# A change to a kernel

A Trainium2 kernel in raw Bass for eight cores. Each change is traced through the code before it is run; then its result is given, and at the end why.

## The inputs

From the reference program:

~~~python
D_MODEL = 1024
BATCH = 16
SEQ = 2048
DEPTH = 2
HEAD_DIM = 64
ROPE_THETA = 10000.0
BLOCK = 128
NORM_EPS = 1e-6
NEG_INF = -1e30
DA_HEADS = D_MODEL // (2 * HEAD_DIM)
DA_QK = DA_HEADS * 2 * HEAD_DIM
DA_V = DA_HEADS * 2 * HEAD_DIM
WINDOW = 128
SW_HEADS = D_MODEL // HEAD_DIM
SW_KV_HEADS = 4
SW_GROUP = SW_HEADS // SW_KV_HEADS
FFN_HIDDEN = ((8 * D_MODEL // 3 + 255) // 256) * 256
N_A = DEPTH // 2
N_B = DEPTH - N_A
def setup_inputs(seed: int = 0) -> dict:
    key = jax.random.key(seed)
    ks = jax.random.split(key, 24)
    f32 = jnp.float32
    def w(k, shape, fan_in):
        return jax.random.normal(k, shape, f32) * (fan_in ** -0.5)
    def gain(k, shape):
        return 1.0 + 0.02 * jax.random.normal(k, shape, f32)
    x = jax.random.normal(ks[0], (BATCH, SEQ, D_MODEL), f32)
    offset = jax.random.randint(ks[1], (BATCH, 1), 0, 4096, dtype=jnp.int32)
    positions = jnp.arange(SEQ, dtype=jnp.int32)[None, :] + offset
    return {
        'x': x,
        'positions': positions,
        'attn_norm': gain(ks[2], (DEPTH, D_MODEL)),
        'ffn_norm': gain(ks[3], (DEPTH, D_MODEL)),
        'w_gate_up': w(ks[4], (DEPTH, D_MODEL, 2 * FFN_HIDDEN), D_MODEL),
        'w_down': w(ks[5], (DEPTH, FFN_HIDDEN, D_MODEL), FFN_HIDDEN),
        'da_w_qkv': w(ks[6], (N_A, D_MODEL, 2 * DA_QK + DA_V), D_MODEL),
        'da_q_norm': gain(ks[7], (N_A, 2, HEAD_DIM)),
        'da_k_norm': gain(ks[8], (N_A, 2, HEAD_DIM)),
        'da_lambda': 0.1 * jax.random.normal(ks[9], (N_A, 4, HEAD_DIM), f32),
        'da_subln': gain(ks[10], (N_A, 2 * HEAD_DIM)),
        'da_w_o': w(ks[11], (N_A, DA_V, D_MODEL), DA_V),
        'kv_norm': gain(ks[12], (D_MODEL,)),
        'w_kv': w(ks[13], (D_MODEL, 2 * SW_KV_HEADS * HEAD_DIM), D_MODEL),
        'k_norm': gain(ks[14], (HEAD_DIM,)),
        'sw_w_q': w(ks[15], (N_B, D_MODEL, SW_HEADS * HEAD_DIM), D_MODEL),
        'sw_q_norm': gain(ks[16], (N_B, HEAD_DIM)),
        'sw_sinks': 0.5 * jax.random.normal(ks[17], (N_B, SW_HEADS), f32),
        'sw_w_o': w(ks[18], (N_B, SW_HEADS * HEAD_DIM, D_MODEL), SW_HEADS * HEAD_DIM),
    }
~~~

## The kernel

This version passes the check below. Parts that the changes do not touch are left out, as marked.

~~~python
import math
from contextlib import ExitStack
import numpy as np
import concourse.bass as bass
import concourse.mybir as mybir
from concourse.bass_utils import run_bass_kernel_spmd
F32 = mybir.dt.float32
BF16 = mybir.dt.bfloat16
I32 = mybir.dt.int32
ALU = mybir.AluOpType
AF = mybir.ActivationFunctionType
AX = mybir.AxisListType
D = 1024
S_LEN = 2048
NSEQ = 2
T = 512
NST = 4
NMT = S_LEN // T
NT = NSEQ * NMT
HID = 2816
NHC = 22
NDN = 11
EPS = 1e-6
NRING = 5
NX = 12
NSTG = 4
LAMBDA_INIT = 0.8 - 0.6 * math.exp(-0.3 * 0)
P_AN0, P_AN1, P_FN0, P_FN1, P_KVN = 0, 8, 16, 24, 32
P_QN0, P_KN0, P_SUB, P_KN1, P_QN1 = 40, 41, 42, 43, 44
P_SINK = 45
P_LAM = 61
P_INVF = 61 + 256
NPC = P_INVF + 1
C_ID, C_MCUR, C_MPREV, C_BONES, C_OMEAN, C_RPERM = 0, 128, 256, 384, 512, 640
NCC = 768
SLABS = ["qk%d" % n for n in range(8)] + ["v0_%d_%d" % (hf, q) for hf in range(2) for q in range(2)]
SLABS += ["wo0_%d" % n for n in range(4)] + ["gu0_%d" % i for i in range(NHC)] + ["dn0_%d" % k for k in range(NDN)]
SLABS += ["k1"] + ["q1_%d" % n for n in range(4)] + ["v1"] + ["wo1_%d" % n for n in range(4)]
SLABS += ["gu1_%d" % i for i in range(NHC)] + ["dn1_%d" % k for k in range(NDN)]
NSLAB = len(SLABS)
SLAB_ID = {s: i for i, s in enumerate(SLABS)}
def layers(s):
    return s < NT, s >= 1
def job_order(s):
    l0, l1 = layers(s)
    a = [(0, j) for j in range(16 if s == 0 else 8)] if l0 else []
    b = [(1, j) for j in range(10)] if l1 else []
    if l0 and l1:
        out = a[:5] + b[:5] + a[5:6] + b[5:8] + a[6:7] + b[8:] + a[7:]
    else:
        out = a + b
    return out, [(2, j) for j in range(8, 16)] if s + 1 < NT else []
NZ = [len(job_order(s)[0]) for s in range(NT + 1)]
JOBS = [job_order(s)[0] + job_order(s)[1] for s in range(NT + 1)]
JB = [sum(len(j) for j in JOBS[:s]) for s in range(NT + 2)]
def job_tile(s, k):
    return s + (0, -1, 1)[JOBS[s][k][0]]
def raw_banks():
    bank, before, held = [], [], {}
    for s in range(NT + 1):
        for k in range(len(JOBS[s])):
            n = JB[s] + k
            b = (0, 1, 4, 2)[k % 4] if k < NZ[s] else n % 2
            bank.append(b)
            before.append(held.get(b))
            held[b] = n
    return bank, before
RAW, RAW_BEFORE = raw_banks()
STAT = (2, 1, 7, 7)
def n_values(s):
    l0, l1 = layers(s)
    return (4 if l1 else 0) + (8 if l0 else 0)
VB = [sum(n_values(q) for q in range(s)) for s in range(NT + 2)]
def swa_units(mt):
    units = []
    for st in range(NST):
        blks = [(st * 128, st, C_MPREV)] if 4 * mt + st > 0 else []
        blks.append((128 + st * 128, st + 1, C_MCUR))
        for g in range(2):
            for bi, blk in enumerate(blks):
                units.append((st, g, bi == 0, bi == len(blks) - 1) + blk)
    return units
def att_steps(u):
    return [(h, j) for h in range(8) for j in range(4 * (u % NMT) + 4)]
def prob_bases():
    bw, ba, n = [], [], 0
    for s in range(NT + 1):
        l0, l1 = layers(s)
        bw.append(n)
        n += len(swa_units((s - 1) % NMT)) if l1 else 0
        ba.append(n)
        n += len(att_steps(s)) if l0 else 0
    return bw, ba
PBW, PBA = prob_bases()
def norm_order():
    order = [(0, 0)]
    for s in range(NT + 1):
        l0, l1 = layers(s)
        order += [(3, s - 1)] if l1 else []
        if l0:
            order += [(1, s)] + ([(0, s + 1)] if s + 1 < NT else []) + [(2, s)]
    return {k: i for i, k in enumerate(order)}
def mask_counts():
    out, n = [], 0
    for s in range(NT + 1):
        l0, l1 = layers(s)
        for _ in swa_units((s - 1) % NMT) if l1 else []:
            n += 1
            out.append((n, True))
        for h, j in att_steps(s) if l0 else []:
            diag = j >= 4 * (s % NMT)
            n += int(diag)
            out.append((n, diag))
    return out
def front_steps(s):
    return {NMT - 1: 47}.get(s % NMT, 18) if all(layers(s)) else 0
def score_banks():
    banks, free, held = [], [], {}
    for s in range(NT + 1):
        l0, l1 = layers(s)
        pairs = [(5, 6)] * len(swa_units((s - 1) % NMT)) if l1 else []
        if l0:
            n = front_steps(s)
            pairs += [(5, 6)] * n + [((5, 6), (7, 5), (6, 7))[k % 3] for k in range(len(att_steps(s)) - n)]
        for p in pairs:
            banks.append(p)
            free.append(tuple(held.get(b, 0) for b in p))
            for half, b in enumerate(p):
                held[b] = 2 * len(banks) - 1 + half
    return banks, free
SBANK, SFREE = score_banks()
MASKED = mask_counts()
NORD = norm_order()
COST = {"raw": 0.87, "bon": 0.22, "rot": 0.22, "sS": 0.22, "sAV": 0.48, "S": 0.22, "AV": 0.48, "t1": 0.35, "t0": 0.35, "ss": 0.22,
        "wo1": 0.87, "g1": 0.87, "u1": 0.87, "wo0": 1.73, "dn1": 2.4, "dn0": 2.4, "nm": 0.7, "g0": 1.73, "u0": 1.73}
def cost(it):
    if it[0] == "gap":
        return it[1]
    if it[0] == "vv":
        return 0.87
    return COST.get(it[0], 0.0)
def weave(a, b):
    ta, tb = sum(map(cost, a)) or 1.0, sum(map(cost, b)) or 1.0
    out, i, j, ca, cb = [], 0, 0, 0.0, 0.0
    while i < len(a) or j < len(b):
        if j == len(b) or (i < len(a) and ca / ta <= cb / tb):
            ca += cost(a[i])
            out.append(a[i])
            i += 1
        else:
            cb += cost(b[j])
            out.append(b[j])
            j += 1
    return [it for it in out if it[0] != "gap"]
def norm_items(k, done_with_sums):
    return done_with_sums + [("rst", k)] + [("nm", k, c) for c in range(8)]
def late_values(s):
    return [("vv", 1, v, hf) for v in (6, 7) for hf in range(2)] if all(layers(s)) else []
def z_items(s):
    l0, l1 = layers(s)
    n = NZ[s]
    vals = ([("vv", 0, st, 0) for st in range(NST)] if l1 else []) + ([("vv", 1, v, hf) for v in range(8) for hf in range(2)] if l0 else [])
    out = []
    chunks = [("nm", 2, c) for c in range(8)]
    if l1 and not l0:
        out += [("ss", 2, 7), ("rst", 2)] + chunks
    for k in range(n + 3):
        if k < n:
            out += [("raw", k, 0), ("raw", k, 1)]
        if 0 <= k - 1 < n:
            out.append(("bon", k - 1))
        if l0 and l1:
            if k == 0:
                out += [("ss", 2, 7), ("rst", 2)]
            if 1 <= k < 4:
                out += chunks[3 * k - 3:3 * k]
        if k >= n and vals:
            out.append(vals.pop(0))
        if 0 <= k - 3 < n:
            out.append(("rot", k - 3))
        if k >= n and vals:
            out.append(vals.pop(0))
    late = len(late_values(s))
    out, vals = out + vals[:3], vals[3:len(vals) - late]
    units = []
    if l1:
        nu = len(swa_units((s - 1) % NMT))
        for k in range(nu + 2):
            if k < nu:
                units.append(("sS", k, 0))
            if 0 <= k - 1 < nu:
                units.append(("smk", k - 1))
            if k >= 2:
                units.append(("sAV", k - 2))
            if k < nu:
                units.append(("sS", k, 1))
    return out + weave(units, vals) + ([("halo",)] if l1 else [])
def x_items(s):
    l0, l1 = layers(s)
    att, dense, up = [], [], []
    if l0:
        steps = att_steps(s)
        for k in range(len(steps) + 2):
            whole = k >= front_steps(s)
            if k < len(steps):
                att += [("S", k, 0), ("S", k, 1)] if whole else [("S", k, 0)]
            if 0 <= k - 1 < len(steps) and steps[k - 1][1] >= 4 * (s % NMT):
                att.append(("mk", k - 1))
            if k >= 2:
                h, j = steps[k - 2]
                if j == 0 and h > 0:
                    att.append(("gap", 0.8))
                att.append(("AV", k - 2))
                if j == 1 and h % 2 == 0 and h > 0:
                    att.append(("tail", h // 2 - 1))
            if k < len(steps) and not whole:
                att.append(("S", k, 1))
            if k < 2:
                att += late_values(s)[2 * k:2 * k + 2]
    if l1:
        dense += [("gap", 1.0)] + [("t1", st) for st in range(NST)] + [("gap", 2.0)]
        for o in range(8):
            dense.append(("wo1", o, 0))
            if o > 0:
                dense.append(("ss", 3, o - 1))
            dense += [("wo1", o, 1), ("sq", 3, o)]
        dense += norm_items(3, [("gap", 2.5), ("ss", 3, 7), ("gap", 2.0)])
        for i in range(NHC):
            up += [("g1", i, 0), ("g1", i, 1), ("u1", i, 0), ("u1", i, 1)]
    m = 1 + max((att.index(it) for it in late_values(s)), default=-1)
    n = att.index(("S", front_steps(s), 0)) if att else 0
    return att[:m] + weave(att[m:n], dense) + weave(att[n:], up)
def y_items(s):
    l0, l1 = layers(s)
    nxt = s + 1 < NT
    a, b = [], []
    if l1:
        for o in range(8):
            b += [("dn1", o, 0), ("dn1", o, 1), ("xo", o)]
            if o < 4 and l0:
                b.append(("xr", 4 + o))
    if l0:
        if not l1:
            a += [("xr", 4 + o) for o in range(4)]
        a += [("gap", 6.0), ("tail", 3), ("gap", 5.0)] + [("t0", st) for st in range(NST)] + [("gap", 4.0)]
        for o in range(8):
            a.append(("wo0", o))
            if o > 0:
                a.append(("ss", 1, o - 1))
            a.append(("sq", 1, o))
        a += [("gap", 1.0)] + norm_items(1, [("ss", 1, 7)]) + [("gap", 2.0)]
        if nxt:
            a[a.index(("t0", 3)) + 1:a.index(("t0", 3)) + 1] = [("pos",)] + [("xs", c) for c in range(4)]
    out = weave(a, b)
    if not l0:
        return out
    early = []
    for i in range(NHC):
        early.append(("g0", i))
        if nxt:
# ... lines 261 to 267 left out
        if nxt:
            if 2 <= i < 6:
                early += [("ss", 0, 2 * (i - 2)), ("ss", 0, 2 * (i - 2) + 1)]
            if i == 5:
                early.append(("rst", 0))
            if 6 <= i < 10:
                early += [("nm", 0, 2 * (i - 6)), ("nm", 0, 2 * (i - 6) + 1)]
# ... lines 275 to 278 left out
    for o in range(8):
        late += [("dn0", o, 0), ("dn0", o, 1)]
        if o > 0:
            late.append(("ss", 2, o - 1))
        late.append(("sq", 2, o))
    keys = []
    for k in range(NZ[s], len(JOBS[s]), 2):
        keys += [("raw", k, 0), ("raw", k, 1), ("gap", 2.5), ("bon", k), ("raw", k + 1, 0), ("raw", k + 1, 1), ("gap", 2.5), ("bon", k + 1)]
        keys += [("gap", 4.5), ("rot", k), ("gap", 4.5), ("rot", k + 1), ("gap", 4.5)]
    return out + weave(keys, late)
PROLOGUE = [("xl", c) for c in range(4)] + [("xs", c) for c in range(4)] + [("pos",)] + [("tab", k) for k in range(18)]
for _c in range(8):
    PROLOGUE += [("sq", 0, _c), ("ss", 0, _c)]
PROLOGUE += [("cast", 0), ("cast", 1), ("rst", 0)] + [("nm", 0, c) for c in range(8)] + [("cast", n) for n in range(2, NRING)]
ITEMS = [z_items(s) + x_items(s) + y_items(s) for s in range(NT + 1)]
def item_slabs(s, it):
    kind = it[0]
# ... lines 296 to 302 left out
    if kind in ("wo0", "wo1"):
        return [(s, "%s_%d" % (kind, it[1] // 2))]
    if kind in ("g0", "u0", "g1", "u1"):
        return [(s, "gu%s_%d" % (kind[1], it[1]))]
    if kind in ("dn0", "dn1"):
# ... lines 308 to 310 left out
def load_order():
    order = []
    for s in range(NT + 1):
        for it in ITEMS[s]:
            order += [k for k in item_slabs(s, it) if k not in order[-400:]]
    return order
LOADS = load_order()
LOAD_ID = {k: n for n, k in enumerate(LOADS)}
CASTS = [name for s, name in LOADS if s == (0 if name in SLABS[:SLAB_ID["k1"]] else 1)]
CAST_ID = {name: m for m, name in enumerate(CASTS)}
FIRST_L1 = SLAB_ID["k1"]
def is_cast(n):
    s, name = LOADS[n]
    return s == (0 if SLAB_ID[name] < FIRST_L1 else 1)
# ... lines 325 to 327 left out
        for i, it in enumerate(ITEMS[s]):
# ... lines 329 to 338 left out
CAST_AT = cast_places()
SLAB_GAIN = {"k1": P_KVN, "v1": P_KVN}
SLAB_GAIN.update(("q1_%d" % n, P_AN1) for n in range(4))
def build_program():
# ... lines 343 to 345 left out
    dr["x"] = nc.dram_tensor("x", [NT, 128, 8, T], F32, kind="ExternalInput").ap()
    dr["pos"] = nc.dram_tensor("pos", [NSEQ, S_LEN], I32, kind="ExternalInput").ap()
    dr["w"] = nc.dram_tensor("w", [NSLAB, 128, 2048], F32, kind="ExternalInput").ap()
    dr["params"] = nc.dram_tensor("params", [128, NPC], F32, kind="ExternalInput").ap()
    dr["consts"] = nc.dram_tensor("consts", [128, NCC], F32, kind="ExternalInput").ap()
    out_d = nc.dram_tensor("out", [NT, 128, 8, T], F32, kind="ExternalOutput").ap()
    wscr = nc.dram_tensor("wscr", [NSLAB, 128, 2048], BF16).ap()
    def sb(name, shape, dt):
        return es.enter_context(nc.sbuf_tensor(name, shape, dt))
    def sem(name):
        return es.enter_context(nc.semaphore(name))
# ... lines 357 to 359 left out
    hA = sb("hA", [128, 8, T], BF16)
# ... lines 361 to 363 left out
    hid = sb("hid", [128, NHC, T], BF16)
# ... lines 365 to 367 left out
    PT = [sb("PT%d" % i, [128, 1024], BF16) for i in range(3)]
# ... lines 369 to 372 left out
    gate = [sb("gate%d" % i, [128, T], F32) for i in range(2)]
# ... lines 374 to 393 left out
    ps = es.enter_context(nc.psum_tensor("ps", [128, 8 * 512], F32))
# ... lines 395 to 414 left out
    a_v, a_p, a_oln, a_ors, a_par, a_cw = sem("a_v"), sem("a_p"), sem("a_oln"), sem("a_ors"), sem("a_par"), sem("a_cw")
    a_tr = [sem("a_tr0"), sem("a_tr1")]
    a_sg = [sem("a_sg0"), sem("a_sg1")]
# ... lines 418 to 422 left out
    d_sg1, d_cw, d_mask = sem("d_sg1"), sem("d_cw"), sem("d_mask")
    d_hid = [sem("d_hid0"), sem("d_hid1")]
    g_init, g_t1, g_rope, g_halo = sem("g_init"), sem("g_t1"), sem("g_rope"), sem("g_halo")
    def bank(b, c0=0, n=512):
        return ps[:, b * 512 + c0: b * 512 + c0 + n]
    def cc(off, n=128):
        return cbf[:, off:off + n]
    def slab_view(n, stride):
        return ring[n % NRING][:].rearrange("p (kc n) -> p kc n", n=stride)
    def xc(t, c):
        return xb[:, (8 * t + c) % NX, :]
    def x_loads(t, c):
        return sum(1 for q in range(t + 1) for k in range(8) if (8 * q + k) % NX == (8 * t + c) % NX)
    def x_ready(t, c):
        return x_in[(8 * t + c) % NX], 16 * x_loads(t, c)
    def x_free(t, c):
        n = x_loads(t, c) - 1
        return (x_out[(8 * t + c) % NX], 16 * n) if n else None
# ... lines 441 to 450 left out
        l1 = s >= 1
# ... lines 452 to 473 left out
    def rot_bank(s, k):
        return 5 + (JB[s] + k) % 2 if k < NZ[s] else 2
    def rope_done(n):
        return (d_rope, (n + 1) // 2), (g_rope, n // 2)
    def rot_free(n):
        return (d_rope, (n + 1) // 2) if n % 2 else (d_t2, n)
    def rope_row(s, k):
        l, j = JOBS[s][k]
        if l == 1:
            return K1T[:, j, 128:640] if j < 2 else q1T[:, j - 2, :]
        tok0 = (job_tile(s, k) % NMT) * T
        return hC[:, j, :] if j < 8 else KT0[:, j - 8, tok0:tok0 + T]
    def halo_count(t):
        return 2 * (t - t // NMT)
    def pe_program(pe):
        arrived = set()
        def weights(s, name):
            n = LOAD_ID[(s, name)]
            if n not in arrived:
                arrived.add(n)
                if is_cast(n):
                    pe.wait_ge(a_cw, CAST_ID[name] + 1)
                    pe.wait_ge(d_cw, CAST_ID[name] + 1)
                else:
                    pe.wait_ge(ring_in[n % NRING], in_value[n])
            return n
        def project(s, name, colo, act, b, kcs=range(8), h_in=None):
            sv = slab_view(weights(s, name), 256)
            for kc in kcs:
                if h_in:
                    pe.wait_ge(h_in[0], h_in[1] + kc + 1)
                mm = pe.matmul(bank(b), lhsT=sv[:, kc, colo:colo + 128], rhs=act[:, kc, :], start=(kc == 0), stop=(kc == 7))
            return mm
        def stats(t, k, c):
            n = 8 * NORD[(k, t)] + c
            pe.wait_ge(a_sq, n + 1)
            pe.matmul(bank(STAT[k]), lhsT=cc(C_OMEAN), rhs=sqn[n % 2][:], start=(c == 0), stop=(c == 7)).then_inc(p_ss, 1)
        def raw(s, k, half):
            n = JB[s] + k
            l, j = JOBS[s][k]
            b = RAW[n]
            if half == 0:
                if RAW_BEFORE[n] is not None:
                    pe.wait_ge(d_qn, RAW_BEFORE[n] + 1)
                if k < 4 and s > 0:
                    if b == 4:
                        pe.wait_ge(d_res[0], 16 * s - 1)
                    elif b == 2:
                        pe.wait_ge(*rot_free(JB[s]))
                if k == NZ[s] and s > 0:
                    pe.wait_ge(d_res[1], 16 * s)
                if l != 1 and (k == 0 or k == NZ[s]):
                    pe.wait_ge(d_h[0], 8 * (job_tile(s, k) + 1))
            kcs = range(4 * half, 4 * half + 4)
            if l != 1:
                mm = project(s + l // 2, "qk%d" % (j // 2), (j % 2) * 128, hA, b, kcs)
            elif j < 2:
                mm = project(s, "k1", j * 128, hB, b, kcs, h_in=(d_h[2], 8 * (s - 1)) if j == 0 else None)
            else:
                mm = project(s, "q1_%d" % ((j - 2) // 2), (j % 2) * 128, hB, b, kcs)
            if half:
                mm.then_inc(p_raw, 1)
        def bones(s, k):
            n = JB[s] + k
            pe.wait_ge(a_qsq, n + 1)
            if n >= 1:
                pe.wait_ge(a_qln, n)
            pe.matmul(bank(3), lhsT=cc(C_BONES), rhs=sqj[n % 2][:], start=True, stop=True).then_inc(p_bon, 1)
        def rotate(s, k):
            n = JB[s] + k
            pe.wait_ge(d_qn, n + 1)
            b = rot_bank(s, k)
            if k >= NZ[s]:
                if n >= 1:
                    pe.wait_ge(*rot_free(n))
            elif n >= 2:
                pe.wait_ge(*rot_free(n - 1))
                if k < 2 and b == 5 and s > 0:
                    pe.wait_ge(d_res[0], 16 * s)
            pe.matmul(bank(b), lhsT=cc(C_RPERM), rhs=qnb[n % 3][:], start=True, stop=True).then_inc(p_rot, 1)
        def values(s, l0, i, half):
            v = i + (4 if l0 and s >= 1 else 0)
            b = (7, 0, 1)[v % 3]
            if half == 0:
                if v >= 3:
                    pe.wait_ge(a_v, VB[s] + v - 2)
                elif v > 0:
                    last = max(n for n in range(JB[s], JB[s] + NZ[s]) if RAW[n] == b)
                    pe.wait_ge(d_qn, last + 1)
            if l0:
                sv = slab_view(weights(s, "v0_%d_%d" % (i // 4, half)), 512)
                st = i % 4
                for kc in range(4):
                    mm = pe.matmul(bank(b), lhsT=hA[:, 4 * half + kc, st * 128:(st + 1) * 128], rhs=sv[:, kc, :],
                                   start=(half == 0 and kc == 0), stop=(half == 1 and kc == 3))
                if half:
                    mm.then_inc(p_v, 1)
            else:
                sv = slab_view(weights(s, "v1"), 256)
                for kc in range(8):
                    mm = pe.matmul(bank(b, 0, 256), lhsT=hB[:, kc, i * 128:(i + 1) * 128], rhs=sv[:, kc, 0:256],
                                   start=(kc == 0), stop=(kc == 7))
                mm.then_inc(p_v, 1)
        def window_scores(s, ui, half):
            step = PBW[s] + ui
            st, g, first, last, kc0, vblk, moff = swa_units((s - 1) % NMT)[ui]
            if ui == 0 and half == 0:
                for w in rope_done(JB[s] + max(JOBS[s].index((1, j)) for j in range(10)) + 1):
                    pe.wait_ge(*w)
                for n in (JB[s] + NZ[s] - 1, JB[s] + NZ[s]):
                    pe.wait_ge(*rot_free(n))
                if (s - 1) % NMT > 0:
                    pe.wait_ge(g_halo, halo_count(s - 1))
            if SFREE[step][half]:
                pe.wait_ge(a_p, SFREE[step][half])
            p0 = 64 * half
            pe.matmul(bank(SBANK[step][half]).rearrange("p (a b) -> p a b", a=4), lhsT=K1T[p0:p0 + 64, g, kc0:kc0 + 128],
                      rhs=q1T[p0:p0 + 64, 4 * g:4 * g + 4, st * 128:(st + 1) * 128], start=True, stop=True,
                      tile_position=(p0, 0)).then_inc(p_sc, 1)
        def window_values(s, ui):
            step = PBW[s] + ui
            st, g, first, last, kc0, vblk, moff = swa_units((s - 1) % NMT)[ui]
            pt = PT[step % 3]
            pe.wait_ge(d_mask, MASKED[step][0])
            if ui == 0:
                pe.wait_ge(a_v, VB[s] + 4)
                pe.wait_ge(d_qn, JB[s] + NZ[s])
            for half in range(2):
                for i in range(4):
                    hd = 4 * (2 * g + half) + i
                    b, q = divmod(hd, 6)
                    if first and q == 0 and 4 * (s - 1) + st > 0:
                        pe.wait_ge(d_ob1, 3 * (4 * (s - 1) + st - 1) + b + 1)
                    p0 = half * 512 + i * 128
                    mm = pe.matmul(bank(2 + b, q * 68, 65), lhsT=pt[:, p0:p0 + 128], rhs=V1[:, vblk, 2 * g + half, 0:65],
                                   start=first and q == 0, stop=last, skip_group_check=True)
            mm.then_inc(p_av, 1)
        def scores(u, k, half):
            mt = u % NMT
            h, j = att_steps(u)[k]
            step = PBA[u] + k
            st0 = max(0, j - 4 * mt)
            N = (NST - st0) * 128
            if k == 0 and half == 0:
                for w in rope_done(JB[u] + NZ[u]):
                    pe.wait_ge(*w)
            if SFREE[step][half]:
                pe.wait_ge(a_p, SFREE[step][half])
            if k == front_steps(u) + 1 and half == 0:
                pe.wait_ge(a_v, VB[u + 1])
                if u > 0:
                    pe.wait_ge(d_h[3], 8 * u)
            p0 = 64 * half
            pe.matmul(bank(SBANK[step][half], 0, N), lhsT=KT0[p0:p0 + 64, h, j * 128:(j + 1) * 128], rhs=hC[p0:p0 + 64, h, st0 * 128:T],
                      start=True, stop=True, tile_position=(p0, 0)).then_inc(p_sc, 1)
        def attend(u, k):
            mt = u % NMT
            h, j = att_steps(u)[k]
            step = PBA[u] + k
            st0 = max(0, j - 4 * mt)
            pt = PT[step % 3]
            if MASKED[step][1]:
                pe.wait_ge(d_mask, MASKED[step][0])
            elif k + 2 >= len(att_steps(u)):
                pe.wait_ge(a_p, 2 * step + 2)
            if k == 0:
                pe.wait_ge(a_v, VB[u + 1] - len(late_values(u)) // 2)
            if (h, j) == (4, 0):
                pe.wait_ge(a_v, VB[u + 1])
# ... lines 643 to 647 left out
            for b in range(3):
# ... lines 649 to 651 left out
                for st, c in groups:
                    p0 = c * 512 + (st - st0) * 128
                    q = st if b < 2 else c
                    mm = pe.matmul(bank(2 + b, q * 129, 129), lhsT=pt[:, p0:p0 + 128], rhs=V0[:, j, h, 0:129],
                                   start=(j == 0 and q == 0), stop=(j == 4 * mt + st), skip_group_check=True)
            mm.then_inc(p_av, 1)
        def transposes(t, l, st):
            if l == 0:
# ... lines 660 to 669 left out
            for c in range(8):
                mm = pe.transpose(out=pb[:, c * 128:(c + 1) * 128], in_=ob[:, st, c * 128:(c + 1) * 128], identity=cc(C_ID))
            mm.then_inc(p_tr[l], 1)
        def out_proj(s, l, o, kcs):
            t = s - l
            if o == 0 and kcs[0] == 0:
                pe.wait_ge(a_tr[l], 4 * t + 4)
            if o >= 2 and kcs[0] == 0:
                pe.wait_ge(d_res[l], 16 * t + o - 1)
            mm = project(s, "wo%d_%d" % (l, o // 2), (o % 2) * 128, hB, (2 if l == 0 else 0) + o % 2, kcs)
            if kcs[-1] == 7:
                mm.then_inc(p_wo[l], 1)
        def gate_up0(u, i, up):
            n = NHC * u + i
            if i >= 2:
                if up:
                    pe.wait_ge(d_hid[0], n - 1)
                else:
                    pe.wait_ge(a_sg[0], n - 1)
            elif up and i == 1 and u > 0:
                pe.wait_ge(d_res[1], 16 * u)
            mm = project(u, "gu0_%d" % i, 128 * up, hC, 4 + 2 * (i % 2) + up, h_in=(d_h[1], 8 * u) if i == 0 and not up else None)
            mm.then_inc(p_u[0] if up else p_g[0], 1)
        def gate_up1(s, i, up, half):
            t = s - 1
            q = 2 * i + up
            if half == 0 and i > 0:
                pe.wait_ge(d_hid[1] if up else d_sg1, NHC * t + i)
            mm = project(s, "gu1_%d" % i, 128 * up, hA, up, range(4 * half, 4 * half + 4),
                         h_in=(d_h[3], 8 * t) if q == 0 else None)
            if half:
                mm.then_inc(p_u[1] if up else p_g[1], 1)
        def down(s, l, o, half):
            t = s - l
            if half == 0:
                if o == 0 and l == 1 and t + 1 < NT:
                    pe.wait_ge(a_p, 2 * PBW[s + 1])
                if o == 0:
                    pe.wait_ge(d_hid[l], NHC * t + NHC - 1)
                elif o == 1:
                    pe.wait_ge(d_hid[l], NHC * t + NHC)
                else:
                    pe.wait_ge(d_res[l], 16 * t + 8 + o - 1)
            for kc in range(11 * half, 11 * half + 11):
                k, i = divmod(o * NHC + kc, 16)
                if o == 0 and kc == NHC - 1:
                    pe.wait_ge(d_hid[l], NHC * t + NHC)
                n = weights(s, "dn%d_%d" % (l, k))
                mm = pe.matmul(bank((4 + o % 2, (7, 0)[o % 2])[l]), lhsT=slab_view(n, 128)[:, i, :], rhs=hid[:, kc, :],
                               start=(kc == 0), stop=(kc == NHC - 1))
                if i == 15 and k < NDN - 1:
                    mm.then_inc(p_dsl[l], 1)
            if half:
                mm.then_inc(p_dn[l], 1)
        def do(s, it):
            kind = it[0]
            if kind == "raw":
                raw(s, it[1], it[2])
            elif kind == "bon":
                bones(s, it[1])
            elif kind == "rot":
                rotate(s, it[1])
            elif kind == "vv":
                values(s, it[1], it[2], it[3])
            elif kind == "sS":
                window_scores(s, it[1], it[2])
            elif kind == "sAV":
                window_values(s, it[1])
            elif kind == "S":
                scores(s, it[1], it[2])
            elif kind == "AV":
                attend(s, it[1])
            elif kind == "t1":
                transposes(s - 1, 1, it[1])
            elif kind == "t0":
                transposes(s, 0, it[1])
            elif kind == "wo1":
                out_proj(s, 1, it[1], range(4 * it[2], 4 * it[2] + 4))
            elif kind == "wo0":
                out_proj(s, 0, it[1], range(8))
            elif kind == "g0" or kind == "u0":
                gate_up0(s, it[1], int(kind == "u0"))
            elif kind == "g1" or kind == "u1":
                gate_up1(s, it[1], int(kind == "u1"), it[2])
            elif kind == "dn0":
                down(s, 0, it[1], it[2])
            elif kind == "dn1":
                down(s, 1, it[1], it[2])
        pe.wait_ge(cbf_in, 16)
        pe.wait_ge(g_init, 4)
        for it in PROLOGUE:
            if it[0] == "ss":
                stats(0, 0, it[2])
        for s in range(NT + 1):
            zs = len(z_items(s))
            for n, it in enumerate(ITEMS[s]):
                if it[0] == "ss":
                    k = it[1]
                    t = {0: s + 1, 1: s, 2: s - 1 if n < zs else s, 3: s - 1}[k]
# ... lines 769 to 771 left out
    def act_program(act):
        def square(t, k, c):
# ... lines 774 to 785 left out
            if n >= 2:
                act.wait_ge(p_ss, n - 1)
            act.activation(out=sqn[n % 2][:], in_=src, func=AF.Square).then_inc(a_sq, 1)
        def recip_root(t, k):
            m = NORD[(k, t)]
            act.wait_ge(p_ss, 8 * m + 8)
            if m > 0:
                act.wait_ge(a_rst, m)
            act.activation(out=rn[:], in_=bank(STAT[k]), func=AF.Ln, bias=epsb[:, 0:1], scale=1.0).then_inc(a_ln, 1)
            act.wait_ge(a_ln, m + 1)
            act.activation(out=bank(STAT[k]), in_=rn[:], func=AF.Exp, scale=-0.5).then_inc(a_rst, 1)
        def job_square(n):
            act.wait_ge(p_raw, n + 1)
            act.activation(out=sqj[n % 2][:], in_=bank(RAW[n]), func=AF.Square).then_inc(a_qsq, 1)
        def job_root(n):
            r = rj[n % 2]
            act.wait_ge(p_bon, n + 1)
            if n >= 2:
                act.wait_ge(d_qn, n - 1)
            act.activation(out=r[:], in_=bank(3), func=AF.Ln, bias=epsb[:, 0:1], scale=1.0).then_inc(a_qln, 1)
            act.wait_ge(a_qln, n + 1)
            act.activation(out=r[:], in_=r[:], func=AF.Exp, scale=-0.5).then_inc(a_qrs, 1)
        def values(s, l0, i):
            v = i + (4 if l0 and s >= 1 else 0)
            b = (7, 0, 1)[v % 3]
            act.wait_ge(p_v, VB[s] + v + 1)
            if l0:
                j, hf = 4 * (s % NMT) + i % 4, i // 4
                act.activation(out=V0[:, j, 4 * hf:4 * hf + 4, 0:128], in_=bank(b).rearrange("p (h e) -> p h e", h=4), func=AF.Copy).then_inc(a_v, 1)
            else:
                if i == 0 and (s - 1) % NMT > 0:
                    act.wait_ge(g_halo, halo_count(s - 1))
                act.activation(out=V1[:, 1 + i, :, 0:64], in_=bank(b, 0, 256).rearrange("p (g d) -> p g d", g=4), func=AF.Copy).then_inc(a_v, 1)
        def probs(step, half, N):
            act.wait_ge(p_sc, 2 * step + half + 1)
            if step >= 3 and half == 0:
                act.wait_ge(p_av, step - 2)
            act.activation(out=PT[step % 3][:, 512 * half:512 * half + N], in_=bank(SBANK[step][half], 0, N), func=AF.Exp, scale=0.125).then_inc(a_p, 1)
        def tail(u, k):
            n = 4 * u + k
            r = ssq[n % 2]
            act.wait_ge(d_ssq, 2 * n + 2)
            act.activation(out=r[:], in_=r[:], func=AF.Ln, bias=eps128[:, 0:1], scale=1.0).then_inc(a_oln, 1)
            act.wait_ge(a_oln, n + 1)
            act.activation(out=r[:], in_=r[:], func=AF.Exp, scale=-0.5).then_inc(a_ors, 1)
        def transposed(t, l, st):
            act.wait_ge(p_tr[l], 4 * t + st + 1)
            dst = hB[:, :, st * 128:(st + 1) * 128]
            src = bank((5 if l == 0 else 0) + st % 2).bitcast(BF16).rearrange("p (c t) -> p c t", c=8)
            if l == 0:
                act.activation(out=dst, in_=src, func=AF.Copy, scale=subg[:, 0:1]).then_inc(a_tr[0], 1)
            else:
                act.activation(out=dst, in_=src, func=AF.Copy).then_inc(a_tr[1], 1)
        def gate0(u, i):
            n = NHC * u + i
            act.wait_ge(p_g[0], n + 1)
            if i >= 2:
                act.wait_ge(d_hid[0], n - 1)
            act.activation(out=sgb[:, i % 2, :], in_=bank(4 + 2 * (i % 2)), func=AF.Silu).then_inc(a_sg[0], 1)
        def gate1(t, i):
            n = NHC * t + i
            act.wait_ge(p_g[1], n + 1)
            if i >= 2:
                act.wait_ge(d_hid[1], n - 1)
            act.activation(out=gate[i % 2][:], in_=bank(0), func=AF.Tanh, scale=0.5).then_inc(a_sg[1], 1)
        def table(t, k):
            if k == 9 or k == 17:
                act.wait_ge(d_tab, 18 * t + k + 1)
                dst = sinT if k == 9 else cosT
                act.activation(out=dst[t % 2][:], in_=t2[0][:], func=AF.Sin, scale=float(2 * np.pi)).then_inc(a_sin, 1)
        def cast(n):
            m, name = CAST_ID[LOADS[n][1]], LOADS[n][1]
            act.wait_ge(w_in[m % NSTG], 16 * (m // NSTG + 1))
            if n >= NRING:
                act.wait_ge(*freed(n - NRING))
                if is_cast(n - NRING):
                    act.wait_ge(ring_out[n % NRING], out_value[n - NRING])
            if name in SLAB_GAIN:
                for kc in range(4):
                    g = SLAB_GAIN[name] + kc
                    last = act.activation(out=ring[n % NRING][:, kc * 256:kc * 256 + 256],
                                          in_=wst[m % NSTG][:, kc // 2, kc % 2 * 256:kc % 2 * 256 + 256], func=AF.Copy, scale=prm[:, g:g + 1])
                last.then_inc(a_cw, 1)
            else:
                act.activation(out=ring[n % NRING][:, 0:1024].rearrange("p (a n) -> p a n", a=2), in_=wst[m % NSTG][:, 0:2, :],
                               func=AF.Copy).then_inc(a_cw, 1)
        act.wait_ge(d_par, 2)
        act.activation(out=lam2[:], in_=lam2[:], func=AF.Exp).then_inc(a_par, 1)
        act.activation(out=esink[:], in_=prm[:, P_SINK:P_SINK + 16], func=AF.Exp).then_inc(a_par, 1)
        act.wait_ge(g_init, 4)
        act.wait_ge(d_par, 5)
        for it in PROLOGUE:
# ... lines 878 to 881 left out
            elif it[0] == "sq":
                square(0, 0, it[2])
            elif it[0] == "rst":
                recip_root(0, 0)
        for s in range(NT + 1):
            zs = len(z_items(s))
            for n, it in enumerate(ITEMS[s]):
                kind = it[0]
                if kind in ("sq", "rst"):
                    t = {0: s + 1, 1: s, 2: s - 1 if n < zs else s, 3: s - 1}[it[1]]
                    if kind == "sq":
                        square(t, it[1], it[2])
                    else:
                        recip_root(t, it[1])
                elif kind == "raw" and it[2] == 1:
                    job_square(JB[s] + it[1])
                elif kind == "bon":
# ... lines 899 to 903 left out
                elif kind == "S":
                    h, j = att_steps(s)[it[1]]
                    probs(PBA[s] + it[1], it[2], (NST - max(0, j - 4 * (s % NMT))) * 128)
                elif kind == "tail":
                    tail(s, it[1])
# ... lines 909 to 920 left out
    def dve_program(dve):
        def table(t, k):
            n = 18 * t
            ta, tb, ti = t1[0], t2[0], t1[1][:].bitcast(I32)
            if k == 0:
                dve.wait_ge(pos_in, 16 * (t + 1))
                dve.tensor_copy(out=ta[:], in_=ti).then_inc(d_tab, 1)
                return
            dve.wait_ge(d_tab, n + k)
            if k == 1:
                dve.tensor_scalar(out=ta[:], in0=ta[:], scalar1=prm[:, P_INVF:P_INVF + 1], scalar2=float(1.0 / (2 * np.pi)),
                                  op0=ALU.mult, op1=ALU.mult).then_inc(d_tab, 1)
                return
            q, i = divmod(k - 2, 8)
            dst = (sinT if q == 0 else cosT)[t % 2]
            if i == 0:
                if q == 1:
                    dve.wait_ge(a_sin, 2 * t + 1)
                dve.tensor_scalar(out=tb[:], in0=ta[:], scalar1=0.25 * q, scalar2=None, op0=ALU.add).then_inc(d_tab, 1)
            elif i == 1:
                dve.tensor_copy(out=ti, in_=tb[:]).then_inc(d_tab, 1)
            elif i == 2:
                dve.tensor_copy(out=dst[:], in_=ti).then_inc(d_tab, 1)
            elif i == 3 or i == 5:
                dve.tensor_tensor(out=tb[:], in0=tb[:], in1=dst[:], op=ALU.subtract).then_inc(d_tab, 1)
            elif i == 4:
                dve.tensor_single_scalar(out=dst[:], in_=tb[:], scalar=0.5, op=ALU.is_gt).then_inc(d_tab, 1)
            elif i == 6:
                dve.tensor_single_scalar(out=dst[:], in_=tb[:], scalar=-0.5, op=ALU.is_lt).then_inc(d_tab, 1)
            else:
                dve.tensor_tensor(out=tb[:], in0=tb[:], in1=dst[:], op=ALU.add).then_inc(d_tab, 1)
        def norm(t, k, c):
            if c == 0:
                dve.wait_ge(a_rst, NORD[(k, t)] + 1)
            dst = {0: hA, 1: hC, 2: hB, 3: hA}[k]
            src = stage[:, c - 4, :] if k == 0 and c >= 4 else xc(t, c)
            if k == 2:
                dve.tensor_tensor(out=dst[:, c, :], in0=src, in1=bank(STAT[k]), op=ALU.mult).then_inc(d_h[k], 1)
                return
            gcol = {0: P_AN0, 1: P_FN0, 3: P_FN1}[k]
            dve.scalar_tensor_tensor(out=dst[:, c, :], in0=src, scalar=prm[:, gcol + c:gcol + c + 1], in1=bank(STAT[k]),
                                     op0=ALU.mult, op1=ALU.mult).then_inc(d_h[k], 1)
        def job_norm(s, k):
            n = JB[s] + k
            l, j = JOBS[s][k]
            gcol = (P_QN0 if j < 8 else P_KN0) if l != 1 else (P_KN1 if j < 2 else P_QN1)
            dve.wait_ge(a_qrs, n + 1)
            if n >= 3:
                dve.wait_ge(p_rot, n - 2)
                dve.wait_ge(g_t1, n - 2)
            dve.scalar_tensor_tensor(out=qnb[n % 3][:], in0=bank(RAW[n]), scalar=prm[:, gcol:gcol + 1], in1=rj[n % 2][:],
                                     op0=ALU.mult, op1=ALU.mult).then_inc(d_qn, 1)
# ... lines 973 to 1000 left out
        def window_values(s, ui):
            st, g, first, last = swa_units((s - 1) % NMT)[ui][:4]
            if last:
                dve.wait_ge(p_av, PBW[s] + ui + 1)
                if g == 0:
                    window_out(s - 1, st, 0)
                else:
                    window_out(s - 1, st, 1)
                    window_out(s - 1, st, 2)
        def mask(step, moff, nq):
            pt = PT[step % 3][:].rearrange("p (c q n) -> p c q n", c=2, n=128)[:, :, 0:nq, :]
            dve.wait_ge(a_p, 2 * step + 2)
            dve.tensor_tensor(out=pt, in0=pt, in1=cc(moff).unsqueeze(1).unsqueeze(1).to_broadcast([128, 2, nq, 128]),
                              op=ALU.mult).then_inc(d_mask, 1)
        psa = ps[:, 2 * 512:4 * 512].rearrange("p (c n) -> p c n", c=2)[:, :, 0:387].rearrange("p c (s e) -> p c s e", e=129)
        psb = bank(4, 0, 258).rearrange("p (c e) -> p c e", e=129)
        def head_out(u, k):
            h, j = att_steps(u)[k]
            if j < 4 * (u % NMT) + 3:
                return
            n = 8 * u + h
# ... lines 1022 to 1045 left out
        def tail(u, k):
            m = 4 * u + k
            dve.wait_ge(a_ors, m + 1)
            if k == 0 and u > 0:
                dve.wait_ge(p_tr[1], 4 * u)
            for i in range(2):
                n = 2 * m + i
                h = 2 * k + i
                dve.tensor_tensor(out=ob[:, :, h * 128:(h + 1) * 128], in0=eo[n % 3],
                                  in1=ssq[m % 2][:, i, :].unsqueeze(2).to_broadcast([128, 4, 128]), op=ALU.mult).then_inc(d_ob, 1)
        def residual(t, l, part, o):
            if l == 0 and part == 0:
                dve.wait_ge(*x_ready(t, o))
            dve.wait_ge((p_dn if part else p_wo)[l], 8 * t + o + 1)
            b = ((2, 0), (4, 7))[part][l] + (o % 2 if l == 0 or part == 0 else -7 * (o % 2))
            dve.tensor_tensor(out=xc(t, o), in0=xc(t, o), in1=bank(b), op=ALU.add).then_inc(d_res[l], 1)
        def gate1(t, i):
            n = NHC * t + i
            dve.wait_ge(a_sg[1], n + 1)
            dve.scalar_tensor_tensor(out=gate[i % 2][:], in0=gate[i % 2][:], scalar=1.0, in1=bank(0),
                                     op0=ALU.add, op1=ALU.mult).then_inc(d_sg1, 1)
        def up1(t, i):
            n = NHC * t + i
            dve.wait_ge(p_u[1], n + 1)
            dve.wait_ge(d_sg1, n + 1)
            dve.scalar_tensor_tensor(out=hid[:, i, :], in0=gate[i % 2][:], scalar=0.5, in1=bank(1),
                                     op0=ALU.mult, op1=ALU.mult).then_inc(d_hid[1], 1)
        def up0(u, i):
            n = NHC * u + i
            dve.wait_ge(p_u[0], n + 1)
            dve.wait_ge(a_sg[0], n + 1)
            dve.tensor_tensor(out=hid[:, i, :], in0=sgb[:, i % 2, :], in1=bank(5 + 2 * (i % 2)), op=ALU.mult).then_inc(d_hid[0], 1)
        def cast(n):
            m, name = CAST_ID[LOADS[n][1]], LOADS[n][1]
            dve.wait_ge(w_in[m % NSTG], 16 * (m // NSTG + 1))
            if n >= NRING:
                dve.wait_ge(*freed(n - NRING))
                if is_cast(n - NRING):
                    dve.wait_ge(ring_out[n % NRING], out_value[n - NRING])
            dst, src = ring[n % NRING][:, 1024:2048], wst[m % NSTG][:, 2:4, :]
            if name in SLAB_GAIN:
                g = SLAB_GAIN[name] + 4
                dve.tensor_tensor(out=dst.rearrange("p (a k n) -> p a k n", a=2, k=2), in0=src.rearrange("p a (k n) -> p a k n", k=2),
                                  in1=prm[:, g:g + 4].rearrange("p (a k) -> p a k", a=2).unsqueeze(3).to_broadcast([128, 2, 2, 256]),
# ... lines 1090 to 1105 left out
        for it in PROLOGUE:
# ... lines 1107 to 1112 left out
        for s in range(NT + 1):
            for n, it in enumerate(ITEMS[s]):
# ... lines 1115 to 1117 left out
                elif kind == "bon":
                    if it[1] in (0, NZ[s]):
                        dve.wait_ge(a_sin, 2 * min(s + (2 if it[1] else 1), NT))
                    job_norm(s, it[1])
# ... lines 1122 to 1125 left out
                elif kind == "smk":
                    mask(PBW[s] + it[1], swa_units((s - 1) % NMT)[it[1]][6], 4)
                elif kind == "mk":
                    mask(PBA[s] + it[1], C_MCUR, 1)
# ... lines 1130 to 1151 left out
    def pool_program(pool):
        def job_cos(s, k):
            n = JB[s] + k
            l, j = JOBS[s][k]
            pool.wait_ge(d_qn, n + 1)
            if n >= 2:
                pool.wait_ge(*((g_rope, n // 2) if n % 2 else (d_rope, n // 2)))
            pool.tensor_tensor(out=t1[n % 2][:], in0=qnb[n % 3][:], in1=cosT[job_tile(s, k) % 2][:], op=ALU.mult).then_inc(g_t1, 1)
        def job_sum(s, k):
            n = JB[s] + k
            if n % 2:
                pool.wait_ge(d_t2, n + 1)
                pool.wait_ge(g_t1, n + 1)
                pool.tensor_tensor(out=rope_row(s, k), in0=t1[1][:], in1=t2[1][:], op=ALU.add).then_inc(g_rope, 1)
        def halo(t):
            if t % NMT < NMT - 1:
                pool.wait_ge(p_av, PBW[t + 1] + len(swa_units(t % NMT)))
                pool.tensor_copy(out=K1T[:, :, 0:128], in_=K1T[:, :, 512:640]).then_inc(g_halo, 1)
                pool.tensor_copy(out=V1[:, 0, :, 0:64], in_=V1[:, 4, :, 0:64]).then_inc(g_halo, 1)
        def x_in_place(t, c):
            if x_free(t, c):
                pool.wait_ge(*x_free(t, c))
            pool.dma_start(out=xc(t, c), in_=dr["x"][t][:, c, :]).then_inc(x_in[(8 * t + c) % NX], 16)
        def x_staged(t, i):
            if t > 0:
                pool.wait_ge(p_tr[0], 4 * t)
            pool.dma_start(out=stage[:, i, :], in_=dr["x"][t][:, 4 + i, :]).then_inc(st_in[i], 16)
        def positions(t):
            if t > 0:
                pool.wait_ge(d_ob, 8 * t)
            q, m = divmod(t, NMT)
            ti = t1[1][:].bitcast(I32)
            pool.dma_start(out=ti, in_=dr["pos"][q:q + 1, m * T:(m + 1) * T].partition_broadcast(128)).then_inc(pos_in, 16)
        def store(t, o):
            pool.wait_ge(d_res[1], 16 * t + 8 + o + 1)
            pool.dma_start(out=out_d[t][:, o, :], in_=xc(t, o)).then_inc(x_out[(8 * t + o) % NX], 16)
# ... lines 1188 to 1192 left out
        for it in PROLOGUE:
# ... lines 1194 to 1231 left out
        def stage_weights(m):
            if m < NSLAB:
                if m >= NSTG:
                    sp.wait_ge(a_cw, m - NSTG + 1)
                    sp.wait_ge(d_cw, m - NSTG + 1)
                sp.dma_start(out=wst[m % NSTG], in_=dr["w"][SLAB_ID[CASTS[m]]].rearrange("p (a n) -> p a n", a=4)).then_inc(w_in[m % NSTG], 16)
# ... lines 1238 to 1267 left out
def host_pack(inputs):
    f = np.float32
    prm = np.zeros((128, NPC), f)
    def pc(v):
        return np.ascontiguousarray(np.asarray(v, f).reshape(8, 128).T)
# ... lines 1273 to 1280 left out
    prm[:, P_KN1] = np.tile(np.asarray(inputs["k_norm"], f), 2)
    prm[:, P_QN1] = np.tile(np.asarray(inputs["sw_q_norm"], f)[0], 2)
# ... lines 1283 to 1285 left out
    prm[:, P_INVF] = np.tile(inv, 4)
# ... lines 1287 to 1293 left out
    R = np.zeros((128, 128), f)
# ... lines 1295 to 1303 left out
    def cols(w):
        n = w.shape[1] // 256
        return w.reshape(8, 128, n, 256).transpose(2, 1, 0, 3).reshape(n, 128, 2048)
# ... lines 1307 to 1322 left out
def pack_x(x):
    return np.ascontiguousarray(x.reshape(NT, T, 8, 128).transpose(0, 3, 2, 1))
def unpack_out(o):
    return o.reshape(NT, 128, 8, T).transpose(0, 3, 2, 1).reshape(NSEQ, S_LEN, D)
_PROG = {}
# ... lines 1328 to 1349 left out
~~~

## The check

Each version is built for the chip and then run in the instruction-level simulator with its race detector on. The run must end, and the outputs must be finite and agree with the reference within bounds. A version can fail by a data race, a semaphore race, a deadlock, NaN or inf, wrong values, a read of memory that it has not written, or a refusal by the build. The simulator fills memory that was never written with NaN and refuses most reads of bytes that still belong to an earlier tile.

## Change 1, to the kernel above

~~~diff
--- before.py
+++ after.py
@@ -60,7 +60,7 @@
     for s in range(NT + 1):
         for k in range(len(JOBS[s])):
             n = JB[s] + k
-            b = (0, 1, 4, 2)[k % 4] if k < NZ[s] else n % 2
+            b = (4, 2, 0, 1)[k % 4] if k < NZ[s] else n % 2
             bank.append(b)
             before.append(held.get(b))
             held[b] = n
@@ -114,6 +114,11 @@
     return out
 def front_steps(s):
     return {NMT - 1: 47}.get(s % NMT, 18) if all(layers(s)) else 0
+def long_att(s):
+    l0, l1 = layers(s)
+    return l0 and (not l1 or s % NMT >= 2)
+def gate_bank(s, i, up):
+    return up if long_att(s) else (0, 1, 7)[(2 * i + up) % 3]
 def score_banks():
     banks, free, held = [], [], {}
     for s in range(NT + 1):
@@ -121,7 +126,7 @@
         pairs = [(5, 6)] * len(swa_units((s - 1) % NMT)) if l1 else []
         if l0:
             n = front_steps(s)
-            pairs += [(5, 6)] * n + [((5, 6), (7, 5), (6, 7))[k % 3] for k in range(len(att_steps(s)) - n)]
+            pairs += [(5, 6)] * n + [((5, 6), (7, 5), (6, 7))[k % 3 if long_att(s) else 0] for k in range(len(att_steps(s)) - n)]
         for p in pairs:
             banks.append(p)
             free.append(tuple(held.get(b, 0) for b in p))
@@ -163,7 +168,7 @@
     out = []
     chunks = [("nm", 2, c) for c in range(8)]
     if l1 and not l0:
-        out += [("ss", 2, 7), ("rst", 2)] + chunks
+        out += [("ss", 2, 7), ("wm", 24, 6), ("rst", 2)] + chunks
     for k in range(n + 3):
         if k < n:
             out += [("raw", k, 0), ("raw", k, 1)]
@@ -201,7 +206,7 @@
     if l0:
         steps = att_steps(s)
         for k in range(len(steps) + 2):
-            whole = k >= front_steps(s)
+            whole = long_att(s) and k >= front_steps(s)
             if k < len(steps):
                 att += [("S", k, 0), ("S", k, 1)] if whole else [("S", k, 0)]
             if 0 <= k - 1 < len(steps) and steps[k - 1][1] >= 4 * (s % NMT):
@@ -215,6 +220,8 @@
                     att.append(("tail", h // 2 - 1))
             if k < len(steps) and not whole:
                 att.append(("S", k, 1))
+            if not l1 and k >= 2:
+                att.append(("wm", 2, 0))
             if k < 2:
                 att += late_values(s)[2 * k:2 * k + 2]
     if l1:
@@ -224,7 +231,7 @@
             if o > 0:
                 dense.append(("ss", 3, o - 1))
             dense += [("wo1", o, 1), ("sq", 3, o)]
-        dense += norm_items(3, [("gap", 2.5), ("ss", 3, 7), ("gap", 2.0)])
+        dense += norm_items(3, [("gap", 2.5), ("ss", 3, 7), ("gap", 2.0)] if l0 else [("wm", 6, 6), ("ss", 3, 7), ("wm", 16, 6)])
         for i in range(NHC):
             up += [("g1", i, 0), ("g1", i, 1), ("u1", i, 0), ("u1", i, 1)]
     m = 1 + max((att.index(it) for it in late_values(s)), default=-1)
@@ -619,7 +626,7 @@
                     pe.wait_ge(*w)
             if SFREE[step][half]:
                 pe.wait_ge(a_p, SFREE[step][half])
-            if k == front_steps(u) + 1 and half == 0:
+            if long_att(u) and k == front_steps(u) + 1 and half == 0:
                 pe.wait_ge(a_v, VB[u + 1])
                 if u > 0:
                     pe.wait_ge(d_h[3], 8 * u)
@@ -693,9 +700,15 @@
         def gate_up1(s, i, up, half):
             t = s - 1
             q = 2 * i + up
-            if half == 0 and i > 0:
-                pe.wait_ge(d_hid[1] if up else d_sg1, NHC * t + i)
-            mm = project(s, "gu1_%d" % i, 128 * up, hA, up, range(4 * half, 4 * half + 4),
+            if half == 0 and long_att(s):
+                if i > 0:
+                    pe.wait_ge(d_hid[1] if up else d_sg1, NHC * t + i)
+            elif half == 0 and q >= 3:
+                if (q - 3) % 2:
+                    pe.wait_ge(d_hid[1], NHC * t + (q - 3) // 2 + 1)
+                else:
+                    pe.wait_ge(d_sg1, NHC * t + (q - 3) // 2 + 1)
+            mm = project(s, "gu1_%d" % i, 128 * up, hA, gate_bank(s, i, up), range(4 * half, 4 * half + 4),
                          h_in=(d_h[3], 8 * t) if q == 0 else None)
             if half:
                 mm.then_inc(p_u[1] if up else p_g[1], 1)
@@ -721,9 +734,14 @@
                     mm.then_inc(p_dsl[l], 1)
             if half:
                 mm.then_inc(p_dn[l], 1)
+        def keep_clock(n, b):
+            for _ in range(n):
+                pe.matmul(bank(b), lhsT=cc(C_OMEAN), rhs=cc(0, 512), start=True, stop=True)
         def do(s, it):
             kind = it[0]
-            if kind == "raw":
+            if kind == "wm":
+                keep_clock(it[1], it[2])
+            elif kind == "raw":
                 raw(s, it[1], it[2])
             elif kind == "bon":
                 bones(s, it[1])
@@ -847,7 +865,7 @@
             act.wait_ge(p_g[1], n + 1)
             if i >= 2:
                 act.wait_ge(d_hid[1], n - 1)
-            act.activation(out=gate[i % 2][:], in_=bank(0), func=AF.Tanh, scale=0.5).then_inc(a_sg[1], 1)
+            act.activation(out=gate[i % 2][:], in_=bank(gate_bank(t + 1, i, 0)), func=AF.Tanh, scale=0.5).then_inc(a_sg[1], 1)
         def table(t, k):
             if k == 9 or k == 17:
                 act.wait_ge(d_tab, 18 * t + k + 1)
@@ -1062,13 +1080,13 @@
         def gate1(t, i):
             n = NHC * t + i
             dve.wait_ge(a_sg[1], n + 1)
-            dve.scalar_tensor_tensor(out=gate[i % 2][:], in0=gate[i % 2][:], scalar=1.0, in1=bank(0),
+            dve.scalar_tensor_tensor(out=gate[i % 2][:], in0=gate[i % 2][:], scalar=1.0, in1=bank(gate_bank(t + 1, i, 0)),
                                      op0=ALU.add, op1=ALU.mult).then_inc(d_sg1, 1)
         def up1(t, i):
             n = NHC * t + i
             dve.wait_ge(p_u[1], n + 1)
             dve.wait_ge(d_sg1, n + 1)
-            dve.scalar_tensor_tensor(out=hid[:, i, :], in0=gate[i % 2][:], scalar=0.5, in1=bank(1),
+            dve.scalar_tensor_tensor(out=hid[:, i, :], in0=gate[i % 2][:], scalar=0.5, in1=bank(gate_bank(t + 1, i, 1)),
                                      op0=ALU.mult, op1=ALU.mult).then_inc(d_hid[1], 1)
         def up0(u, i):
             n = NHC * u + i
~~~

### Trace

1. Hunks in order.
- `raw_banks`: zone jobs use `(4, 2, 0, 1)[k % 4]`, formerly (0, 1, 4, 2).
- New `long_att(s)`, `gate_bank(s, i, up)`: bank choices over 0, 1, 7.
- `score_banks`: the triple rotation applies only where `long_att`; else (5, 6).
- `z_items`: for s=8, `("wm", 24, 6)` between the last sum and `rst`.
- `x_items`: `whole` needs `long_att`; for s=0 a `("wm", 2, 0)` per k>=2; for s=8 `wm` of 6 and 16 matmuls on bank 6 around `("ss", 3, 7)`.
- `scores`: the waits on `a_v` and `d_h[3]` at `front_steps(u) + 1` now only where long.
- `gate_up1`: for short s, a three-bank rotation with `d_sg1`/`d_hid[1]` waits.
- `keep_clock`: unsignalled matmuls, lhsT `cc(C_OMEAN)`, rhs `cc(0, 512)`.
- ACT `gate1`, DVE `gate1`/`up1`: read `gate_bank(t + 1, i, ...)`.

2. Which s are short? s=0 has no l1, so long. s=2, 3, 6, 7 are long; s=1, 4, 5 are short; s=8 has no l0, so `long_att` is False. The engines agree: PE passes s, and ACT and DVE pass t+1=s.

3. First zone jobs. k=0 now takes bank 4. Its last user in s-1 is `down` l=0 with `4 + o % 2`, so o=6. `if b == 4: pe.wait_ge(d_res[0], 16 * s - 1)`: residual o=6 of tile s-1 is increment 16(s-1)+8+7=16s-1. That matches. Bank 5, the o=7 bank, keeps its own wait in `rotate`.

4. k=1 takes bank 2. Users before it: key rotations, the k=0 statistics, `wo0`. `rot_free(JB[s])`: JB is 0, 24, 50, ..., 180, 198, all even, so the wait is `(d_t2, JB[s])`, the last rotation's multiply. Could the wait, two jobs earlier than before, hang? That rotation is a PE item of the previous phase, so its producer precedes it; the DVE body is left out. Norm 0 reads of bank 2 are covered by `d_h[0]` at k=0 (l=0) for s<8; in the prologue case s=0, k=0 waits for `d_h[0]` 8, so k=1 finds bank 2 read out. At s=8 the last bank 2 use is `wo0`, ahead of k=0's wait for `d_res[0]` 127.

5. k=2, 3 take banks 0, 1. For s=1..7, `RAW_BEFORE` names the last key jobs JB-2, JB-1, with a `d_qn` wait. At s=8 there were no key jobs in s=7, and `dn1` o=7 used bank 0 there. Is its residual waited for? `elif up and i == 1 and u > 0: pe.wait_ge(d_res[1], 16 * u)` in s=7 waits for 112, which is 16 each for tiles 0..6, including that residual. Bank 1's earlier user, norm 1, is passed through `d_h[1]`.

6. End of the zone. With NZ=18 the last jobs are k=14 on bank 0, 15 on 1, 16 on 4, 17 on 2. `values` computes `last = max(...)` from `RAW`, so v=1 waits for job 14 and v=2 for job 15. Banks 4 and 2 are next written by `window_values`, which at ui=0 waits `d_qn` for JB+NZ. For s=0 (NZ=16), `attend` follows `scores` k=0, which waits `rope_done(JB + NZ)`; all ropes done implies all `d_qn`. At s=8 NZ=10, last on banks 0 and 1 are k=6 and 7; same code. v=0 on bank 7 needs the norm 2 reads done: the k1 projection's `h_in` covers all eight chunks.

7. Short scores on (5, 6). `SFREE` half 0 for step k is the count 2(k-1)+1 of the previous step's half 0. The item order is S(k,0), mk(k-1), AV(k-2), S(k,1). An unmasked AV(k-2) needs `a_p` >= 2(k-2)+2 = 2k-2; S(k,0) has waited for 2k-1. The last two steps take the explicit `a_p` wait. `probs` step waits `p_av >= step - 2`, meaning AV(step-3), an item before it. No cycle appears.

8. Removed waits for short s. They guarded bank 7 for scores, which no longer touch it. The remaining user is the gate rotation: q=0, 1, 2 give banks 0, 1, 7. q=2 has no release wait. Bank 7 holds the norm 3 statistics, read by DVE. q=0 carries `h_in=(d_h[3], 8 * t)`, four chunks in half 0 and four in half 1, so `d_h[3]` 8t+8 is observed before q=2. Bank 7 values (v<=9) were released by `attend` k=0, with `a_v` at VB-2. Late values on 0 and 1 meet `transposes`, partly left out and not changed in placement. The last `wo1` results in banks 0 and 1 were read before norm 3 could finish.

9. Rotation, middle and end. q=3 (up 1, bank 0): q-3=0, waits `d_sg1` 22t+1; DVE `gate1(0)` reads bank 0 after ACT's Tanh, so both readers are done. q=4 (gate 2, bank 1): `d_hid[1]` 22t+1, up 0's reader. q=5 (bank 7): `d_sg1` 22t+2. q=43 (bank 1): q-3=40, gate 20, bank 40%3=1, waits `d_sg1` 22t+21. All producers are earlier items.

10. Hand-over to `dn1`: o=0 uses bank 7, last held by q=41 (up 20); wait `d_hid` 22t+21 is exactly that. o=1 uses bank 0, held by q=42 (gate 21); waits `d_hid` 22t+22, which follows `d_sg1`. The later `dn1` bank 7 reads end before u0 i=1 by `d_res[1]`. In long s, bank 7 belongs to scores and o=0's `a_p` wait remains.

11. `wm` at s=0, bank 0, N=512 fp32: one bank. The first occurs after AV 0, which waited `a_v` VB[1], all eight values; raw readers are done by `rope_done`. No other engine reads bank 0 until key jobs rewrite it. `cc(0, 512)` lies inside 768 columns, loaded before the `cbf_in` wait. Operands are bf16 in SBUF, output is PSUM, and each matmul is its own group.

12. `wm` at s=8, bank 6. In z, the last holders were gate 21 of s=7 (bank 4+2=6, read by ACT Silu); DVE up 21 waits `a_sg[0]`, and `dn0` waited all of `d_hid[0]`. Score readers came earlier. The later rotations into bank 6 are ordered by the PE queue: the Trainium skill states that matmuls start and complete in program order. In x, the last window score in bank 6 was read before `mask`, which waits `a_p` 2step+2, and `window_values` waited `d_mask`. The open statistics group is in bank 7, so a start in bank 6 does not clear its bits; the skill confines the clear to the bank written.

13. Does the new item kind disturb other engines? PE handles it first in `do`; `cost` gives 0. The dispatch of `act_program`, `pool_program`, and the bodies of `item_slabs` and `cast_places` are partly left out; unhandled kinds already pass through each engine, for instance `sq` on PE. Nothing printed breaks.

14. Weighing: no unordered access or cycle was found. The riskiest new access is q=2 into bank 7 for short s, closed by the `h_in` wait at q=0; next is `dn1` o=0 on bank 7, closed by `d_hid[1]` at 22t+21. The residual risk is in left-out cast and dispatch lines. The forecast is that the version should pass.

Verdict before the run: it passes the check (chance of passing: 85 in 100).

### Result

The version passed the check. It also gave the right result on a Trainium2 chip.

## Why change 1 passed

A near version failed with a data race:

~~~text
PsumBankConflict: PSUM bank conflict (core 0): Activation READ(ps) and the earlier PE WRITE(ps) both use PSUM bank 0, partitions 0-31, and nothing orders them: the earlier instruction is PE instruction #236 and engine Activation is only synchronized with PE instructions through #232.
Prior Instruction I-395 :  PE Matmult out=[dt.float32@ps_set:[[4096, 128], [1, 512]]] in=[dt.bfloat16@cbf_set:[[768, 128], [1, 512]], dt.bfloat16@cbf_set+512:[[768, 128], [1, 128]]] start_tensor_calc=True stop_tensor_calc=True tile_size=(128, 128) tile_position=(0, 0) 
[cut]
~~~

From that version to this one:

~~~diff
--- before.py
+++ after.py
@@ -221,5 +221,5 @@
             if k < len(steps) and not whole:
                 att.append(("S", k, 1))
-            if not l1:
+            if not l1 and k >= 2:
                 att.append(("wm", 2, 0))
             if k < 2:
~~~

The weakest place is the new `("wm", 2, 0)` in s=0: `keep_clock` writes bank 0 with no wait and no increment, so it relies entirely on the PE items before it.

Bank 0 holds value results (`b = (7, 0, 1)[v % 3]`: v=1, 4, 7), which ACT copies out with `a_v`. With `k >= 2` the first such item follows `AV` 0. There `attend` executes `if k == 0: pe.wait_ge(a_v, VB[u + 1] - len(late_values(u)) // 2)`. For u=0 there are no late values and VB[1]=8, so all eight copies are finished. PE's program order covers the later items.

The near version emitted the item at k=0 and k=1 too, before any `AV`. The message shows exactly such a matmul: lhsT at `cbf_set+512` (`C_OMEAN`), a 512-column rhs, output in `ps`, named as PE #236. The Activation read of bank 0 is ordered only through #232. The reader is not named, but a count of the PE matmuls fits it: 8 sums, 128 `raw`, 16 `bon`, 16 `rot` and 64 value matmuls make #232 the last matmul of v=7, and two scores and the two fillers of k=0 bring #236. So the reader is the copy of v=7, the last value on that bank, which waits for `p_v` 8 and for nothing later.

The deciding rule is the PSUM bank rule of the Trainium skill, which the message applies: two engines on one bank and quadrant need an order. On a chip such an overlap would be a collision; the near version on the chip is not run.

The trace in hindsight. The forecast was right. Step 11 decided it: "The first occurs after AV 0, which waited `a_v` VB[1], all eight values". VB[1] recounts to 8, and the near run shows the same item failing without that order.

Step 7 is false in "The last two steps take the explicit `a_p` wait". They are j=4mt+2 and 4mt+3, both masked, so `if MASKED[step][1]` takes them to `d_mask` and the `elif` is not reached. The order still holds, since `mask` waits for `a_p` 2step+2.

Step 8 left late values against `transposes` on left-out lines, and step 13 rested on left-out dispatch code; the pass settles both doubts for the simulator.

To carry over. When filler matmuls without semaphores are added to a bank that another engine has been reading, find the earlier wait on the same PE queue that proves those reads finished, and check that the first filler is issued after it.
